# A change to a kernel

A Trainium2 kernel in raw Bass. Each change is traced through the code before it is run; then its result is given, and at the end why.

## The inputs

From the reference program:

~~~python
D_MODEL = 1024
BATCH = 1
SEQ = 512
DEPTH = 2
D_MIX = D_MODEL
W_CONV = D_MIX // 4
W_GLA = D_MIX // 4
W_MLA = D_MIX // 4
W_CFM = D_MIX // 4
SC_WIDTH = 3
GLA_HEADS = 4
GLA_DV = W_GLA // GLA_HEADS
GLA_DK = GLA_DV // 2
GLA_LOWRANK = 16
GLA_TAU = 16.0
GLA_CHUNK = 64
MLA_HEADS = 4
MLA_V_DIM = W_MLA // MLA_HEADS
MLA_NOPE = 64
MLA_ROPE = 32
MLA_Q_RANK = 256
MLA_KV_RANK = 128
ROPE_BASE = 10000.0
Q_BLOCK = 128
CFM_WIDTH = 31
D_FF = 2816
FFN_CONV_WIDTH = 3
DN_ALPHA = (2.0 * DEPTH) ** 0.25
DN_BETA = (8.0 * DEPTH) ** -0.25
EPS = 1e-5
SPLIT_SIZES = (
    W_CONV, W_CONV, W_CONV,
    GLA_HEADS * GLA_DK, GLA_HEADS * GLA_DK, W_GLA, W_GLA,
    GLA_LOWRANK, GLA_LOWRANK,
    MLA_Q_RANK, MLA_KV_RANK, MLA_ROPE,
    2 * W_CFM,
)
D_IN = sum(SPLIT_SIZES)
CHUNK = 64
N_MEM = 256
ROPE_THETA = 10000.0
LN_EPS = 1e-5
POOL_GROUPS = 4
POOL_GROUP_DIM = 128
POOL_WINDOWS = (2, 4, 8, 16)
POOL_WIDTH = POOL_GROUPS * POOL_GROUP_DIM
ATT_HEADS = 8
ATT_HEAD_DIM = 64
def setup_inputs(seed=0):
    out = dict(first_inputs(seed))
    for name, value in second_inputs(seed + 1).items():
        if name != "x":
            out[name + "_2"] = value
    return out
def setup_inputs(seed=0):
    import zlib
    import numpy as np
    out = dict(_drawn_inputs(seed))
    spreads = {}
    factors = {'b_gla_a': 5.862,
     'g_gla_head': 10.802,
     'g_mla_q': 5.06,
     'g_cfm_ln': 16.157,
     'b_cfm_ln': 11.242,
     'b_in_2': 6.198,
     'pool_scale_2': 8.989}
    for name, (base, spread) in spreads.items():
        noise = np.random.default_rng([zlib.crc32(name.encode()), seed]).standard_normal(out[name].shape)
        drawn = base * np.exp(spread * noise) if base else spread * noise
        out[name] = __import__('jax').numpy.asarray(drawn.astype(out[name].dtype))
    for name, factor in factors.items():
        out[name] = (out[name] * factor).astype(out[name].dtype)
    return out
~~~

## The kernel

This version passes the check below. Parts that the changes do not touch are left out, as marked.

~~~python
from contextlib import ExitStack
import concourse.bass as bass
from concourse import mybir
P = 128
S = 512
NT = S // P
D = 1024
KC = D // P
L = 2
F32 = mybir.dt.float32
F32R = mybir.dt.float32r
I32 = mybir.dt.int32
# ... lines 13 to 16 left out
ADD, SUB, MUL, MAX, MIN = ALU.add, ALU.subtract, ALU.mult, ALU.max, ALU.min
# ... lines 18 to 27 left out
MH, NOPE, ROPE, MD = 4, 64, 32, 96
R0 = NOPE
MLA_SCALE = MD ** -0.5
NE, NG = 16, 4
# ... lines 32 to 35 left out
K_ID, K_SWA, K_SWB, K_TRF, K_TRB, K_HEAD, K_BLK, K_FREQ, K_CNT, K_REV, K_TOK, K_BNO, K_END = (
# ... lines 37 to 40 left out
def shape_constants():
# ... lines 42 to 47 left out
    c[i ^ 32, K_SWB + i] = 1.0
# ... lines 49 to 68 left out
COUNTS = {
# ... lines 70 to 73 left out
    "h_st": (0, 0, 4),
# ... lines 75 to 95 left out
    "ga_mm": (0, 2, 0),
    "kd_tr": (0, 2, 0),
    "gla_scores": (0, 8, 0),
# ... lines 99 to 105 stand in the diff
    "at_tr": (0, 16, 32),
    "at_out": (0, 16, 32),
    "tok_tr": (0, 4, 4),
    "tile_sum": (0, 6, 3),
    "mem_tr": (0, 0, 4),
    "iw_tr": (0, 0, 1),
    "ix_s": (0, 0, 24),
    "m_s": (0, 0, 16),
    "m_t": (0, 0, 16),
    "m_o": (0, 0, 16),
    "a_ot": (0, 0, 4),
    "rt_tr": (0, 0, 1),
    "rt_rank": (0, 0, 1),
    "slot_mm": (0, 0, 1),
    "gb_ld": (2, 4, 4),
    "norm_sd": (4, 8, 8),
    "norm_hi": (8, 16, 16),
    "tab_sin": (1, 0, 0),
    "par_ld": (0, 13, 9),
    "proj_ev": (0, 16, 21),
# ... lines 126 to 151 left out
    "gt_sig": (0, 0, 25),
    "mg_hi": (0, 0, 8),
    "rb_ld": (0, 0, 4),
    "rt_sc": (0, 0, 1),
# ... lines 156 to 159 left out
    "gt_use": (0, 0, 26),
# ... lines 161 to 175 left out
    "head_rope": (0, 5, 13),
# ... lines 177 to 197 left out
    "mg_lo": (0, 0, 8),
    "rt_oh": (0, 0, 1),
    "be_ok": (0, 0, 1),
    "slot_oh": (0, 0, 1),
    "rt_dest": (0, 0, 1),
# ... lines 203 to 219 left out
    def __init__(self, name, sem, step=1):
        self.name, self.sem, self.step = name, sem, step
# ... lines 222 to 224 left out
    def at(self, lane, k):
        layer_is = self.counts[lane.block]
        if lane.block == 2 and self.paced:
            layer_is -= self.paced * TURN_MAX
            k = lane.past * self.paced + k
        return lane.layer * (layer_is * self.step) + (self.first[lane.block] + k) * self.step
    def up(self, lane):
        lane.raised[self] = lane.raised.get(self, 0) + 1
        return self.step
    def last(self, lane, back=0):
        k = lane.raised[self] - back
        if lane.turn is not None:
            k = lane.turn[1] * TURNS.get(lane.turn[0], {}).get(self.name, 0) + k
        return self.at(lane, k)
class Lane:
    def __init__(self, eng, began):
        self.eng, self.began = eng, began
# ... lines 242 to 261 left out
    def alone(self, value):
        value = self.eng.to_reg(value) if self.block else value
        self.eng.wait_ge(self.began, 1)
        return value
class Stream:
# ... lines 267 to 303 left out
    def load(self, sp, j, parts, turn=0, size=RAW):
        assert len(parts) == 2
        sp.eng.wait_ge(self.split, sp.alone(self.number(sp, j, turn, size) + 1))
        for dst, src in parts:
            sp.eng.dma_start(dst, src).then_inc(self.loaded[j % RAW], 16)
# ... lines 309 to 337 left out
class Feed:
# ... lines 339 to 356 left out
    def load(self, sp, n, src):
# ... lines 358 to 361 left out
        sp.eng.dma_start(dst, src).then_inc(self.loaded[n % self.RAW // 2], 16)
# ... lines 363 to 384 left out
def flat(ap):
    return ap.rearrange("p a b -> p (a b)")
def over(ap, shape):
    return ap.broadcast_to(shape)
def build(nc, t, out):
    ctx = ExitStack()
    with ctx:
# ... lines 392 to 395 left out
        def signal(name, step=1):
            return Signal(name, sem(name), step)
# ... lines 398 to 402 left out
        konst = sb("konst", [P, K_END])
        gb = sb("gb", [P, 2, D])
        cosA, sinA = sb("cosA", [P, S]), sb("sinA", [P, S])
        cosB, sinB = sb("cosB", [P, S]), sb("sinB", [P, S])
# ... lines 407 to 410 left out
        ones = sb("ones", [P, P])
# ... lines 412 to 418 left out
        ident = konst[:, K_ID:K_ID + P]
        bank = [ctx.enter_context(nc.psum_tensor(f"bank{i}", [P, S], F32)) for i in range(8)]
# ... lines 421 to 465 left out
        spare = flat(glu[:])[:, 0:NT * W]
# ... lines 467 to 471 left out
        ld, ld_x = signal("ld_start", 16), signal("ld_x", 16)
        v_step, a_step = signal("v_step"), signal("a_step")
        set_up = signal("set_up")
        tab_arg, tab_sin, tab_mm, tab_ev = signal("tab_arg"), signal("tab_sin"), signal("tab_mm"), signal("tab_ev")
        gb_ld = signal("gb_ld", 16)
        norm_var, norm_sd, norm_z = signal("norm_var"), signal("norm_sd"), signal("norm_z")
        tile_sum = signal("tile_sum")
        norm_tr, norm_hi, norm_lo = signal("norm_tr"), signal("norm_hi"), signal("norm_lo")
        par_ld = signal("par_ld", 16)
        par_tr, par_col = signal("par_tr"), signal("par_col")
        proj_ev = signal("proj_ev")
        ga_mm, la_part, la_x, gexp = signal("ga_mm"), signal("la_part"), signal("la_x"), signal("gexp")
        gv_ev = signal("gv_ev")
        rms_in, rms_sq, rms_mm, rms_rs = signal("rms_in"), signal("rms_sq"), signal("rms_mm"), signal("rms_rs")
        y_val, y_hi, y_lo = signal("y_val"), signal("y_hi"), signal("y_lo")
        cfm_mm, cfm_ln, c_done = signal("cfm_mm"), signal("cfm_ln"), signal("cfm_conv")
        kd_val, kd_tr, kd_ev = signal("kd_val"), signal("kd_tr"), signal("kd_ev")
        g_q, g_s, g_m, g_o, g_st, g_state, g_oev = (signal(n) for n in (
            "gla_q", "gla_scores", "gla_masked", "gla_out", "gla_kv", "gla_state", "gla_out_read"))
        tok_ms, tok_sd, tok_y, tok_tr, tok_hi, tok_lo = (signal(n) for n in (
            "tok_ms", "tok_sd", "tok_y", "tok_tr", "tok_hi", "tok_lo"))
        c_val, c_h, c_l = signal("c_val"), signal("c_h"), signal("c_l")
        head_ev, head_sw, head_rope, k_cp, v_ev = (signal(n) for n in (
# ... lines 495 to 502 left out
        def norm_v(V, n, last_unit, summed=None):
# ... lines 504 to 518 left out
            def variance(i):
                V.eng.wait_ge(v_step.sem, V.alone(v_step.last(V)))
                V.eng.bn_aggr(mv[:, i, :], flat(stats[:, i, :, :])).then_inc(norm_var.sem, norm_var.up(V))
# ... lines 522 to 572 left out
        def norm_a(A, n, held=True, rows_scaled=None):
# ... lines 574 to 634 left out
        def chunk(T, units, j, out_bank, cols=slice(0, P), turn=0, size=RAW, kc=KC, n=S, src=None, between=None):
# ... lines 636 to 664 left out
        GA, KR, CQ, CKV = SLOT[12], SLOT[12], SLOT[13], SLOT[15]
# ... lines 666 to 723 left out
        def rows_products(T, tile, first, count, held, x_hi, x_lo, late=None, order=None, ready=None):
# ... lines 725 to 781 left out
        def tensor1(T):
            pe = T.eng
            begun_units(T, LAST, 0)
            def projected(k):
# ... lines 786 to 791 left out
                elif k >= 14:
                    T.eng.wait_ge(proj_ev.sem, proj_ev.at(T, k))
                elif k >= 2:
                    T.eng.wait_ge(proj_ev.sem, proj_ev.at(T, k if k == 8 else k - 1))
# ... lines 796 to 807 left out
            def values(j):
                wh, wl = ring.weights(T, U_GV + j)
                if j == 0:
                    T.eng.wait_ge(v_ev.sem, v_ev.at(T, 2))
                    T.eng.wait_ge(head_rope.sem, head_rope.at(T, 5))
# ... lines 813 to 824 left out
            def dense_work():
                for what, k, _ in BEGUN:
# ... lines 827 to 830 left out
                    elif what == "mean":
                        T.eng.wait_ge(proj_ev.sem, proj_ev.at(T, 13))
# ... lines 833 to 848 left out
            def gla_scores(n):
# ... lines 850 to 855 left out
                pe.matmul(bank[B_GS][:], eqk[:, d, 1, c * P:c * P + P], flat(qbd[:]), start=True, stop=True).then_inc(g_s.sem, g_s.up(T))
# ... lines 857 to 878 left out
            T.eng.wait_ge(proj_ev.sem, proj_ev.at(T, 4))
# ... lines 880 to 892 left out
            def swap(r):
                if r >= 2:
                    T.eng.wait_ge(head_rope.sem, head_rope.at(T, r - 1))
                src = qh[0:MD, r, :] if r < MH else proj[0:MD, KR, :]
                pe.matmul(bank[4 + r % 2][0:MD, :], konst[0:MD, K_SWA:K_SWA + MD], src, start=True, stop=True).then_inc(head_sw.sem, head_sw.up(T))
# ... lines 898 to 909 left out
            T.eng.wait_ge(proj_ev.sem, proj_ev.at(T, 7))
# ... lines 911 to 954 left out
            T.eng.wait_ge(proj_ev.sem, proj_ev.at(T, 16))
# ... lines 956 to 980 left out
        def squares_a(A, srcs):
            for i, src in enumerate(srcs):
                A.eng.activation(sq[:, i, :], src, ACT.Square).then_inc(rms_sq.sem, rms_sq.up(A))
        def rstd_a(A, r, b, scale=1.0):
# ... lines 985 to 990 left out
        def gain_a(A, first, dst, src):
            for i in range(2):
                A.eng.wait_ge(y_val.sem, y_val.at(A, first + i + 1))
                A.eng.activation(xT_hi[:, dst + i, :], src[i], ACT.Copy, scale=col(G_BR + dst + i)).then_inc(y_hi.sem, y_hi.up(A))
# ... lines 995 to 1001 left out
        def scalar1(A):
# ... lines 1003 to 1021 left out
            def evicted(k):
                unit_done(U_OF[k])
                c = ORDER[k]
                act.activation(proj[:, SLOT[c], :], bank[CHUNK_BANK[k]][:], ACT.Sigmoid if c in (1, 3) else ACT.Copy).then_inc(proj_ev.sem, proj_ev.up(A))
# ... lines 1026 to 1031 left out
            A.eng.wait_ge(proj_ev.sem, proj_ev.last(A))
# ... lines 1033 to 1064 left out
            A.eng.wait_ge(head_rope.sem, head_rope.at(A, 5))
# ... lines 1066 to 1089 left out
            for n in range(17):
                if n:
# ... lines 1092 to 1094 left out
                    act.activation(flat(pT[(n - 1) % 2][:]), bank[B_TR][:], ACT.Copy).then_inc(at_te.sem, at_te.up(A))
# ... lines 1096 to 1155 left out
        def tap_of(i, s, tap):
            first = W_UP + 22 * (s % 2) + s // 2 + tap * 44
            return flat(pcol[:, first:].rearrange("p (n a) -> p n a", a=1)[:, bass.ds(i * 2, 1), :])
        def gain_v(V, first, dst, src):
            for i in range(2):
                V.eng.wait_ge(y_hi.sem, y_hi.at(V, first + i + 1))
                V.eng.scalar_tensor_tensor(xT_lo[:, dst + i, :], src[i], col(G_BR + dst + i),
                                                  xT_hi[:, dst + i, :].bitcast(F32), MUL, SUB).then_inc(y_lo.sem, y_lo.up(V))
        def tok_ms_v(V, w, src):
            V.eng.tensor_tensor(spare, flat(src[:]), flat(src[:]), MUL).then_inc(v_step.sem, v_step.up(V))
# ... lines 1166 to 1168 left out
        def tok_y_v(V, k, src):
# ... lines 1170 to 1172 left out
            V.eng.tensor_tensor(src[:], src[:], over(gst[:, 32:36].unsqueeze(2), [P, NT, W]), MUL).then_inc(tok_y.sem, tok_y.up(V))
# ... lines 1174 to 1179 left out
        def vector1(V):
# ... lines 1181 to 1188 left out
            def short_conv(i):
                c, hh, b = (proj[:, SLOT[x + i], :] for x in (6, 8, 4))
                V.eng.wait_ge(proj_ev.sem, proj_ev.at(V, POS[4 + i] + 1))
# ... lines 1192 to 1202 left out
            def conformer(count):
                for _ in range(min(count, len(taps))):
                    tap, i = taps.pop(0)
                    w = col(W_CF + 2 * tap + i)
                    if tap == 0:
                        V.eng.wait_ge(proj_ev.sem, proj_ev.at(V, POS[2 * i + 1] + 1))
# ... lines 1209 to 1229 left out
            for hh in range(MH + 1):
                r = qh[R0:MD, hh, :] if hh < MH else proj[R0:MD, KR, :]
                o = r if hh < MH else kh[R0:MD, 0, :]
                V.eng.wait_ge(head_sw.sem, head_sw.at(V, hh + 1))
                v.tensor_tensor(turn, bank[4 + hh % 2][R0:MD, :], sinA[R0:MD, :], MUL).then_inc(v_step.sem, v_step.up(V))
                v.tensor_tensor(r, r, cosA[R0:MD, :], MUL).then_inc(v_step.sem, v_step.up(V))
                V.eng.wait_ge(v_step.sem, v_step.last(V))
                v.tensor_tensor(o, r, turn, ADD).then_inc(head_rope.sem, head_rope.up(V))
                V.eng.wait_ge(head_rope.sem, head_rope.last(V))
            V.eng.wait_ge(la_part.sem, la_part.at(V, 4))
            for d in range(2):
                v.scalar_tensor_tensor(lax[:, d, :], lax[:, d, :], 0.0, qikd[:, d, 0, :], MIN, SUB).then_inc(v_step.sem, v_step.up(V))
                V.eng.wait_ge(v_step.sem, v_step.last(V))
                for c in range(NT):
                    cs = slice(c * P, c * P + P)
                    v.tensor_tensor_scan(eqk[:, d, 0, cs], ones[:], lax[:, d, cs], 0.0, MUL, ADD).then_inc(v_step.sem, v_step.up(V))
# ... lines 1246 to 1276 left out
            head = konst[:, K_HEAD:K_HEAD + GH].unsqueeze(2)
# ... lines 1278 to 1280 left out
            def gla_read(n):
# ... lines 1282 to 1291 left out
                elif n == 3:
                    v.memset(state[:], 0.0).then_inc(g_state.sem, g_state.up(V))
                    V.eng.wait_ge(g_state.sem, g_state.last(V))
            def gla_mask(n):
                d = n // 4
                if n % 4 != 3:
                    V.eng.wait_ge(g_st.sem, g_st.at(V, n + 1 if n < 4 else n))
                    v.tensor_tensor(stnew[:], bank[B_GKV][:, 0:W], konst[:, K_BLK:K_BLK + W], MUL).then_inc(v_step.sem, v_step.up(V))
                    V.eng.wait_ge(v_step.sem, v_step.last(V))
                V.eng.wait_ge(g_s.sem, g_s.at(V, n + 1))
                tri = konst[:, K_TRF + P * d:K_TRF + P * d + P].unsqueeze(1)
# ... lines 1303 to 1305 left out
            def gla_heads():
                og16 = flat(og[:]).rearrange("p (g n) -> p g n", n=GVD)
# ... lines 1308 to 1397 left out
        ROPED, POOL0, MQ_0 = 13, 13, 17
# ... lines 1399 to 1409 left out
        qk = s5("qk", [P, 8, S])
        vv = s5("vv", [P, NT, S])
        iq = s5("iq", [P, 4, S])
# ... lines 1413 to 1418 left out
        up = s5("up", [P, 4, S])
# ... lines 1420 to 1444 left out
        feed = Feed(sem, [wt[:, i, :] for i in range(Feed.RAW)],
                    *([w[:, i, :] for i in range(2)] + [flat(x[:, 4 + 2 * i:6 + 2 * i, :]) for i in range(2)]
# ... lines 1447 to 1454 left out
        oh = s7("oh", [P, 3, NT, NE])
# ... lines 1456 to 1469 left out
        work = [flat(mk[:, x:x + 2, :]) for x in (0, 2)]
        prow_b = vv[:, 0, 0:P]
        v_bias = mvv[:, 0, :]
        iwT = mvv[0:AH, 1, :]
        rel = [up[:, x, :] for x in range(2)]
# ... lines 1475 to 1481 stand in the diff
        h_dram = nc.dram_tensor("h_rows", (S, D), F32).ap()
        mem_tr, mem_hi, mem_lo, iw_fm, iw_tr, iw_ev, mk_ev, mv_ev, pool_hi, pool_lo = (signal(n) for n in (
            "mem_tr", "mem_hi", "mem_lo", "iw_fm", "iw_tr", "iw_ev", "mk_ev", "mv_ev", "pool_hi", "pool_lo"))
        ix_s, ix_rel, ix_use, a_sc, a_or, a_ot, a_oh, a_ol = (signal(n) for n in (
            "ix_s", "ix_rel", "ix_use", "a_sc", "a_or", "a_ot", "a_oh", "a_ol"))
        m_s, m_mx, m_p, m_t, m_te, m_o = (signal(n) for n in ("m_s", "m_mx", "m_p", "m_t", "m_te", "m_o"))
        gt_sig, gt_use, mg_hi, mg_lo, rt_sc, rt_oh, rt_rank, rt_dest, be_ok, rt_tr, slot_oh, slot_mm = (signal(n) for n in (
            "gt_sig", "gt_use", "mg_hi", "mg_lo", "rt_sc", "rt_oh", "rt_rank", "rt_dest", "be_ok", "rt_tr", "slot_oh", "slot_mm"))
        x_tr, x_hi, x_lo, act_h, h_val, h_tr, h_hi, h_lo, y_ev, yg_use = (signal(n) for n in (
# ... lines 1491 to 1497 stand in the diff
        OUT2_HOMES = [flat(x[:, c:c + 2, :]) for x, c in ((d_lo, 0), (d_lo, 2), (bm_lo, 0), (bm_lo, 2), (b_lo, 0), (b_lo, 2), (b_hi, 8), (b_hi, 10))]
        ring.hold(2, U2_OUT + 4, [U2_OUT - 1] * 4, OUT2_HOMES)
        def loads2(E):
# ... lines 1501 to 1505 left out
            def pairs(j0, src, c0):
                for j in range(4):
                    dst = ring.raw[(j0 + j) % RAW][:, :].rearrange("p (k n) -> p k n", k=2)
                    ring.load(E, j0 + j, [(dst[:, k:k + 1, :], src[:, 2 * j + k:2 * j + k + 1, c0:c0 + S]) for k in range(2)])
# ... lines 1510 to 1535 left out
            def expert_load(n):
                w, e, k = Feed.UNITS[n]
                if w < 2:
                    src = t[("w1_2", "w3_2")[w]][bass.ds(l, 1), e, :, :].rearrange("o (p k) n -> (o p) k n", p=P)[:, 2 * k:2 * k + 2, :]
                else:
                    src = t["w2_2"][bass.ds(l, 1), e, :, :].rearrange("o (k p) n -> (o p) k n", p=P)[:, k, :]
                feed.load(E, n, src)
            E.eng.wait_ge(mg_lo.sem, E.alone(mg_lo.at(E, KC)))
# ... lines 1544 to 1547 left out
            for i in range(NT):
                E.eng.wait_ge(norm_z.sem, E.alone(norm_z.at(E, i + 1)))
                sp.dma_start(h_dram[i * P:i * P + P, :], h[:, i, :]).then_inc(h_st.sem, h_st.up(E))
            for n in range(Feed.RAW, len(Feed.UNITS)):
                expert_load(n)
            E.eng.wait_ge(be_ok.sem, E.alone(be_ok.at(E, 1)))
# ... lines 1554 to 1556 left out
            with sp.Fori(0, NOV) as bb:
                E.loop("sp_moe", bb)
                with E.eng.If(bb < E.turns):
# ... lines 1560 to 1563 left out
                    for i in range(6):
                        if i < 4:
                            src = (w1, w3)[i // 2][bass.ds(le, 1), :, 4 * (i % 2):4 * (i % 2) + 4, :].rearrange("o p k n -> (o p) k n")
                            dst = wt[:, 2 * i:2 * i + 2, :].rearrange("p a (k n) -> p (a k) n", n=S)
                        else:
                            src = w2[bass.ds(le, 1), :, 2 * (i % 2):2 * (i % 2) + 2, :].rearrange("o p k n -> (o p) k n")
                            dst = wt[:, 2 * i:2 * i + 2, :]
                        sp.dma_start(dst, src).then_inc(ov_wt.sem, ov_wt.up(E))
                E.loop_end(NOV)
        def splits2(G):
# ... lines 1574 to 1584 left out
            G.eng.wait_ge(rt_dest.sem, G.alone(rt_dest.at(G, 1)))
            G.eng.wait_ge(h_st.sem, G.alone(h_st.at(G, 4)))
# ... lines 1587 to 1602 left out
            G.eng.wait_ge(be_ok.sem, G.alone(be_ok.at(G, 1)))
# ... lines 1604 to 1639 left out
        def tensor2(T):
            pe = T.eng
            begun_units(T, LAST, 0)
            def vectors_turned():
                T.eng.wait_ge(par_ld.sem, T.alone(par_ld.at(T, PAR2)))
# ... lines 1645 to 1651 stand in the diff
                        for m in range(2):
# ... lines 1653 to 1664 stand in the diff
                i, c = 1 + n // AH, n % AH // 2
                if n == 0:
                    T.eng.wait_ge(head_rope.sem, head_rope.at(T, 5))
# ... lines 1668 to 1670 left out
                for x, r in enumerate((slice(0, 64), slice(64, P))):
                    pe.matmul(bank[IX_BANK[x]][:, 0:(i + 1) * P], iq[r, c, i * P:i * P + P], ikd[r, 0:(i + 1) * P],
                              start=True, stop=True).then_inc(ix_s.sem, ix_s.up(T))
            for c in range(5):
                if c == 2:
                    vectors_turned()
                if c >= 3:
# ... lines 1678 to 1685 stand in the diff
            last.then_inc(ring.done, 1)
            for j in range(4):
                wh, wl = ring.weights(T, U2_V + j)
                for x, i in enumerate(V_ORDER):
                    if j == 0 and i < 2:
                        T.eng.wait_ge(proj_ev.sem, proj_ev.at(T, 4 + i))
                    for kk in range(2):
                        k, cs, n = 2 * j + kk, slice(i * P, i * P + P), slice(kk * S, kk * S + S)
# ... lines 1694 to 1702 stand in the diff
                    for i in range(NT):
                        last = pe.transpose(bank[7][:, AH * i:AH * i + AH], iwT[:, i * P:i * P + P], ident[0:AH, 0:AH])
                    last.then_inc(iw_tr.sem, iw_tr.up(T))
            for c in range(5, 21):
                if c < 8:
                    T.eng.wait_ge(gv_ev.sem, gv_ev.at(T, c - 4))
                else:
                    T.eng.wait_ge(proj_ev.sem, proj_ev.at(T, c - 2))
# ... lines 1711 to 1718 stand in the diff
            for j in range(4):
                if j >= 2:
                    T.eng.wait_ge(mk_ev.sem, mk_ev.at(T, j - 1))
                chunk(T, ring, U2_MK + j, bank[4 + j % 2], n=NM, src=tuple([m[:, k, :] for k in range(KC)] for m in (memT_hi, memT_lo)))
            wh, wl = (w[:, 0:S].rearrange("p (g e) -> p g e", g=4) for w in ring.weights(T, U2_PW))
            T.eng.wait_ge(proj_ev.sem, proj_ev.at(T, 21))
# ... lines 1725 to 1735 left out
            def gate_and_branch(f):
# ... lines 1737 to 1741 left out
                if f > 16:
                    T.eng.wait_ge(gt_use.sem, gt_use.at(T, f - 1))
                elif f:
                    T.eng.wait_ge(gt_sig.sem, gt_sig.at(T, f))
                yield from passes(u, KC, [xT_hi[:, k, :] for k in range(KC)], [xT_lo[:, k, :] for k in range(KC)], bank[gate][:])
                if 0 < f <= 16:
                    T.eng.wait_ge(gt_use.sem, gt_use.at(T, f))
# ... lines 1749 to 1799 left out
            for i in range(NT):
                fill(M_PIECES[18 + i])
                T.eng.wait_ge(m_or.sem, m_or.at(T, min(i + 3, 4)))
                if i >= 2:
                    T.eng.wait_ge(tok_lo.sem, tok_lo.at(T, i - 1))
                for c in range(4):
# ... lines 1806 to 1811 stand in the diff
                    nk = (i + 1) * P
                    if u:
                        T.eng.wait_ge(a_sc.sem, a_sc.at(T, 2 * u))
                    for x, r in enumerate((slice(0, 64), slice(64, P))):
                        last = pe.matmul(bank[2 + x][:, 0:nk], qk[r, n, i * P:i * P + P], qk[r, 4 + n, 0:nk], start=True, stop=True)
# ... lines 1817 to 1844 left out
            rows_products(T, 0, U2_OUT, KC, len(OUT2_HOMES) // 2, mT_hi, mT_lo, late=lambda: T.eng.wait_ge(gt_use.sem, gt_use.at(T, 24)),
                          ready=lambda k: T.eng.wait_ge(mg_lo.sem, mg_lo.at(T, k + 1)))
# ... lines 1847 to 1852 left out
                if half == 0:
                    turned_rows(T, NT - 1)
            last.then_inc(ring.done, 1)
            T.eng.wait_ge(rt_sc.sem, T.alone(rt_sc.at(T, 1)))
            for i in range(NT):
                last = pe.transpose(bank[2][:, NE * i:NE * i + NE], scT[:, i * P:i * P + P], ident[0:NE, 0:NE])
            last.then_inc(rt_tr.sem, rt_tr.up(T))
            T.eng.wait_ge(rt_oh.sem, rt_oh.at(T, 1))
            pe.matmul(bank[1][:, 0:NT * NE], konst[:, K_TRF:K_TRF + P], flat(oh[:, 2, :, :]), start=True, stop=True)
            pe.matmul(bank[1][:, NT * NE:2 * NT * NE], ones[:], flat(oh[:, 2, :, :]), start=True, stop=True).then_inc(rt_rank.sem, rt_rank.up(T))
            T.eng.wait_ge(slot_oh.sem, slot_oh.at(T, 1))
            for n in range(2 * NT):
                last = pe.matmul(bank[3][:, 0:NB + 1], slot_p[:, n, :], slot_b[:, n, :], start=n == 0, stop=n == 2 * NT - 1)
            last.then_inc(slot_mm.sem, slot_mm.up(T))
            def rows_turned(src):
                src = src[:].rearrange("p (c k) -> p k c", k=KC)
                for y in range(2):
                    for k in range(4):
                        last = pe.transpose(bank[y][:, k * P:k * P + P], src[:, 4 * y + k, :], ident)
                    yield last
# ... lines 1873 to 1929 left out
            T.eng.wait_ge(be_ok.sem, T.alone(be_ok.at(T, 1)))
            T.pace(pace)
            with pe.Fori(0, NOV) as bb:
                T.loop("t_moe", bb)
                with T.eng.If(bb < T.turns):
# ... lines 1935 to 1939 left out
                    for w in range(2):
                        for k in range(KC):
                            src = wt[:, 4 * w + k // 2, (k % 2) * S:(k % 2) * S + S]
                            last = pe.matmul(bank[2 + w][:], ov_xT[:, k, :], src, start=k == 0, stop=k == KC - 1)
# ... lines 1944 to 1956 left out
        def gt_sig_done(lane):
            return lane.raised.get(gt_sig, 0)
        def gt_use_done(lane):
            return lane.raised.get(gt_use, 0)
        def scalar2(A):
# ... lines 1962 to 1974 left out
            for m in range(2):
                act.dma_start(memrow[:, m, :], mem[:, m, :]).then_inc(rb_ld.sem, rb_ld.up(A))
            A.eng.wait_ge(par_col.sem, par_col.at(A, 1))
            pdest = [ikd[:]] + [iq[:, c, :] for c in range(4)] + [qk[:, 4 + c, :] for c in range(4)] + [qk[:, c, :] for c in range(4)] \
# ... lines 1979 to 1987 left out
            for c in range(21):
                if 5 <= c < SCORED:
                    for _ in range(12 if c == 5 else 4):
                        relu()
                A.eng.wait_ge(ring.done, ring.products(A, V_CH[c]))
# ... lines 1993 to 1998 stand in the diff
                if c >= 19:
                    if c == 19:
                        A.eng.wait_ge(ring.hi_made, A.alone(ring.hi_is(A, U2_MK - 1)))
                    ring.high(A, U2_MK + c - 19)
                if c == ROPED + 2:
# ... lines 2004 to 2024 left out
            def sigmoids(upto):
                for _ in range(upto - gt_sig_done(A)):
# ... lines 2027 to 2029 left out
                    if f >= 2:
                        A.eng.wait_ge(gt_use.sem, gt_use.at(A, f - 1))
                    act.activation(sg[f % 2][:], bank[gate_banks(f)[0]][:], ACT.Sigmoid, bias=col(B_GT + 8 * n + d)).then_inc(gt_sig.sem, gt_sig.up(A))
# ... lines 2033 to 2053 left out
            for u in range(NT * PAIRS + 3):
# ... lines 2055 to 2062 left out
                if 0 < u <= NT * PAIRS:
                    for k in (2 * u - 2, 2 * u - 1):
# ... lines 2065 to 2068 left out
                        act.activation(flat(apT[k % 2])[:, 0:nk], bank[4 + k % 2][:, 0:nk], ACT.Copy).then_inc(at_te.sem, at_te.up(A))
# ... lines 2070 to 2080 left out
            for k in range(KC):
                A.eng.wait_ge(gt_use.sem, gt_use.at(A, 17 + k if k < 2 else 24))
                act.activation(mT_hi[k], merged[k], ACT.Copy).then_inc(mg_hi.sem, mg_hi.up(A))
# ... lines 2084 to 2087 left out
            act.dma_start(rbias[:], over(t["router_bias_2"].rearrange("(o n) -> o n", o=1), [P, NE])).then_inc(rb_ld.sem, rb_ld.up(A))
            act.dma_start(row128[:], t["konst"][:, K_END:K_END + P]).then_inc(rb_ld.sem, rb_ld.up(A))
            A.eng.wait_ge(ring.done, ring.products(A, U2_R))
            act.activation(scT[:], bank[0][0:NE, :], ACT.Sigmoid).then_inc(rt_sc.sem, rt_sc.up(A))
# ... lines 2092 to 2095 left out
            def hidden_high(e):
                A.eng.wait_ge(h_tr.sem, h_tr.at(A, e + 1))
                act.activation(flat(hT_hi[:]), bank[4][:], ACT.Copy).then_inc(h_hi.sem, h_hi.up(A))
# ... lines 2099 to 2124 left out
            A.eng.wait_ge(be_ok.sem, A.alone(be_ok.at(A, 1)))
            A.pace(pace)
            with act.Fori(0, NOV) as bb:
                A.loop("a_moe", bb)
                with A.eng.If(bb < A.turns):
# ... lines 2130 to 2135 left out
                    act.activation(flat(ov_hT[:]), bank[4][:], ACT.Copy).then_inc(ov_read.sem, ov_read.up(A))
# ... lines 2137 to 2141 left out
            for ended in (x_hi, act_h, h_hi, y_ev, gt_sig):
                act.nop().then_inc(ended.sem, ended.up(A))
        def vector2(V):
# ... lines 2145 to 2148 left out
            def memory_low():
                for b in range(4):
                    V.eng.wait_ge(mem_hi.sem, mem_hi.at(V, b + 1))
                    v.tensor_tensor(memT_lo[:, 2 * b:2 * b + 2, :], bank[4 + b][:].rearrange("p (k m) -> p k m", k=2),
# ... lines 2153 to 2163 stand in the diff
                w, x = 2 << g4, up[:, g4, :]
                V.eng.wait_ge(proj_ev.sem, proj_ev.at(V, POOL0 + g4 + 1))
                cur, sh, k = x, 1, 0
                while sh < w:
                    nxt = work[k % 2]
# ... lines 2169 to 2174 left out
                v.tensor_tensor(cur[:, 0:16], cur[:, 0:16], konst[:, K_CNT + 16 * g4:K_CNT + 16 * g4 + 16], MUL).then_inc(v_step.sem, v_step.up(V))
# ... lines 2176 to 2206 left out
            v.tensor_scalar(flat(iwc), bank[7][:, 0:NT * AH], AH ** -0.5, None, MUL).then_inc(iw_ev.sem, iw_ev.up(V))
# ... lines 2208 to 2213 left out
            for c in range(5, ROPED):
# ... lines 2215 to 2236 left out
            def products(upto):
                for _ in range(upto - gt_use_done(V)):
# ... lines 2239 to 2241 left out
                    if f:
                        V.eng.wait_ge(gt_use.sem, gt_use.last(V))
                    V.eng.wait_ge(gt_sig.sem, gt_sig.at(V, f + 1))
                    V.eng.wait_ge(ring.done, ring.products(V, U2_G + 2 * f + 1))
                    if n == 0:
                        v.tensor_tensor(merged[d], sg[f % 2][:], br, MUL).then_inc(gt_use.sem, gt_use.up(V))
                    else:
                        v.tensor_tensor(br, sg[f % 2][:], br, MUL).then_inc(v_step.sem, v_step.up(V))
                        V.eng.wait_ge(v_step.sem, v_step.last(V))
                        v.tensor_tensor(merged[d], merged[d], br, ADD).then_inc(gt_use.sem, gt_use.up(V))
# ... lines 2252 to 2310 left out
            for k in range(KC):
                if k == 2:
                    products(len(GATED))
                V.eng.wait_ge(mg_hi.sem, mg_hi.at(V, k + 1))
                v.tensor_tensor(mT_lo[k], merged[k], mT_hi[k].bitcast(F32), SUB).then_inc(mg_lo.sem, mg_lo.up(V))
            norm_v(V, 0, U2_OUT + KC - 1)
            V.eng.wait_ge(rt_tr.sem, rt_tr.at(V, 1))
            v.tensor_copy(flat(rsc[:]), bank[2][:, 0:NT * NE]).then_inc(v_step.sem, v_step.up(V))
            V.eng.wait_ge(v_step.sem, v_step.last(V))
            V.eng.wait_ge(rb_ld.sem, rb_ld.at(V, 4))
            v.tensor_tensor(rbi[:], rsc[:], over(rbias[:].unsqueeze(1), [P, NT, NE]), ADD).then_inc(v_step.sem, v_step.up(V))
            V.eng.wait_ge(v_step.sem, v_step.last(V))
            b4 = flat(rbi[:]).rearrange("p (g x) -> p g x", x=4)
# ... lines 2324 to 2337 left out
            def first_best(hot, src, n):
                v.tensor_reduce(rbest[:, :, 0:1], src, AX.X, MAX).then_inc(v_step.sem, v_step.up(V))
                V.eng.wait_ge(v_step.sem, v_step.last(V))
                v.tensor_tensor(hot, src, over(rbest[:, :, 0:1], [P, NT, n]), ALU.is_equal).then_inc(v_step.sem, v_step.up(V))
                V.eng.wait_ge(v_step.sem, v_step.last(V))
                v.tensor_tensor(hot, hot, over(konst[:, K_REV:K_REV + n].unsqueeze(1), [P, NT, n]), MUL).then_inc(v_step.sem, v_step.up(V))
# ... lines 2344 to 2356 left out
            first_best(oh[:, 0, :, :], rbi[:], NE)
            v.scalar_tensor_tensor(rbi[:], oh[:, 0, :, :], 2 * HIDE, rbi[:], MUL, ADD).then_inc(v_step.sem, v_step.up(V))
            V.eng.wait_ge(v_step.sem, v_step.last(V))
            first_best(oh[:, 1, :, :], rbi[:], NE)
            v.tensor_tensor(oh[:, 2, :, :], oh[:, 0, :, :], oh[:, 1, :, :], ADD).then_inc(rt_oh.sem, rt_oh.up(V))
            V.eng.wait_ge(rt_oh.sem, rt_oh.last(V))
            V.eng.wait_ge(rt_rank.sem, rt_rank.at(V, 1))
            rank = bank[1][:, 0:NT * NE].rearrange("p (i e) -> p i e", i=NT)
            v.tensor_copy(rbi[:], bank[1][:, NT * NE:2 * NT * NE].rearrange("p (i e) -> p i e", i=NT)).then_inc(v_step.sem, v_step.up(V))
            V.eng.wait_ge(v_step.sem, v_step.last(V))
            for i in range(1, NT):
                v.tensor_tensor(rbi[:, i, :], rbi[:, i, :], rbi[:, i - 1, :], ADD).then_inc(v_step.sem, v_step.up(V))
                V.eng.wait_ge(v_step.sem, v_step.last(V))
# ... lines 2370 to 2377 left out
            v.tensor_tensor_scan(pend[:], ones[:, 0:NE], nblk[:], 0.0, MUL, ADD).then_inc(v_step.sem, v_step.up(V))
# ... lines 2379 to 2381 left out
            number = konst[:, K_BNO:K_BNO + NE]
# ... lines 2383 to 2390 left out
            for a in range(2):
                v.tensor_tensor(hot2[:], rtmp[:], oh[:, a, :, :], MUL).then_inc(v_step.sem, v_step.up(V))
# ... lines 2393 to 2408 left out
            for a in range(2):
                v.tensor_tensor(slot_b[:, NT * a:NT * a + NT, :], slot_b[:, NT * a:NT * a + NT, :],
                                       over(konst[:, K_TOK:K_TOK + NT].unsqueeze(2), [P, NT, NB + 1]), MUL).then_inc(v_step.sem, v_step.up(V))
            v.tensor_tensor(slot_p[:], over(d128[:].unsqueeze(2), [P, 2 * NT, P]),
                                   over(row128[:].unsqueeze(1), [P, 2 * NT, P]), ALU.is_equal).then_inc(slot_oh.sem, slot_oh.up(V))
            V.eng.wait_ge(slot_oh.sem, slot_oh.last(V))
            V.eng.wait_ge(slot_mm.sem, slot_mm.at(V, 1))
            v.tensor_copy(slots[:], bank[3][:, 0:NB + 1]).then_inc(rt_dest.sem, rt_dest.up(V))
            for n in range(Feed.SPLIT):
                feed.low(V, n)
            v.tensor_copy(desti[:], dest[:]).then_inc(v_step.sem, v_step.up(V))
            for a in range(2):
                v.tensor_tensor(rtmp[:], rsc[:], oh[:, a, :, :], MUL).then_inc(v_step.sem, v_step.up(V))
# ... lines 2422 to 2432 left out
            v.tensor_tensor(bcmp[:], over(pend[:].unsqueeze(1), [P, NOV, NE]),
                                   over(konst[:, K_BNO:K_BNO + NOV].unsqueeze(2), [P, NOV, NE]), ALU.is_le).then_inc(v_step.sem, v_step.up(V))
# ... lines 2435 to 2437 left out
            v.tensor_scalar(bei[:], bef[:], NE - 1.0, None, MIN).then_inc(be_ok.sem, be_ok.up(V))
# ... lines 2439 to 2443 left out
            def hidden_low(e):
                V.eng.wait_ge(h_hi.sem, h_hi.at(V, e + 1))
                v.tensor_tensor(flat(hT_lo[:]), bank[4][:], flat(hT_hi[:]).bitcast(F32), SUB).then_inc(h_lo.sem, h_lo.up(V))
# ... lines 2447 to 2461 left out
            V.eng.wait_ge(be_ok.sem, V.alone(be_ok.last(V)))
# ... lines 2463 to 2480 left out
            for ended in (x_lo, h_val, h_lo, gt_use, gt_use):
                v.nop().then_inc(ended.sem, ended.up(V))
        def finish(E):
# ... lines 2484 to 2487 left out
            E.eng.wait_ge(h_st.sem, h_st.at(E, NT))
# ... lines 2489 to 2493 left out
        def loads0(E):
# ... lines 2495 to 2498 left out
            sp.dma_start(konst[:], t["konst"][:, 0:K_END]).then_inc(ld.sem, ld.up(E))
            sp.dma_start(proj[0:N_ANGLES, 3, :], t["konst"][0:N_ANGLES, K_TURN:N_KONST]).then_inc(ld.sem, ld.up(E))
            for i in range(NT):
                sp.dma_start(h[:, i, :], x_rows[:, i, :]).then_inc(ld_x.sem, ld_x.up(E))
        def gpsimd0(G):
# ... lines 2504 to 2508 left out
            g.memset(ones[:], 1.0).then_inc(set_up.sem, set_up.up(G))
# ... lines 2510 to 2528 left out
        def scalar0(A):
# ... lines 2530 to 2533 left out
            for n, tab in enumerate((sinA, cosA, sinB, cosB)):
# ... lines 2535 to 2537 left out
        def vector0(V):
# ... lines 2539 to 2543 left out
            freq, quarter, half_pi = (konst[0:N_ANGLES, K_FREQ + k:K_FREQ + k + 1] for k in range(3))
# ... lines 2545 to 2603 left out
def kernel(**inputs):
# ... lines 2605 to 2609 left out
    for name in INPUTS + ["konst"]:
        a = shape_constants() if name == "konst" else np.ascontiguousarray(inputs[name])
# ... lines 2612 to 2617 left out
~~~

## The check

Each version is built for the chip and then run in the instruction-level simulator with its race detector on. The run must end, and the outputs must be finite and agree with the reference within bounds. A version can fail by a data race, a semaphore race, a deadlock, NaN or inf, wrong values, a read of memory that it has not written, or a refusal by the build. The simulator fills memory that was never written with NaN and refuses most reads of bytes that still belong to an earlier tile.

## Change 1, to the kernel above

~~~diff
--- before.py
+++ after.py
@@ -99,7 +99,8 @@
     "gla_kv": (0, 6, 0),
     "gla_out": (0, 8, 0),
     "rms_mm": (0, 5, 0),
-    "head_sw": (0, 5, 13),
+    "head_sw": (0, 5, 0),
+    "turn_ld": (0, 0, 52),
     "at_scores": (0, 16, 16),
     "cfm_mm": (0, 1, 0),
     "cfm_conv": (0, 1, 0),
@@ -1475,7 +1476,7 @@
         mem_p, mem_pT = ([mem_pp[:, x + y, :] for x in range(2)] for y in (0, 2))
         apT = [gb[:, 0, x * S:x * S + S].rearrange("p (x t) -> p x t", t=P) for x in range(2)]
         otok = gb[:, 1, 0:S]
-        ikd, turned = cosA, sinA
+        ikd, turned = cosA, [sinA[:], *work]
         sg = [cosA, sinA]
         merged = [(iq, up)[k // 4][:, k % 4, :] for k in range(KC)]
         mT_hi, mT_lo = ([b_hi[:, x + k, :] if k < 2 else xT[:, k, :] for k in range(KC)] for x, xT in ((0, xT_hi), (2, xT_lo)))
@@ -1491,7 +1492,7 @@
             "x_tr", "x_hi", "x_lo", "act_h", "h_val", "h_tr", "h_hi", "h_lo", "y_ev", "yg_use"))
         ov_begin, ov_products, ov_read, ov_val = (signal(n) for n in ("ov_begin", "ov_products", "ov_read", "ov_val"))
         ov_wt, ov_x, ov_st = (signal(n, 16) for n in ("ov_wt", "ov_x", "ov_st"))
-        h_st, rb_ld = (signal(n, 16) for n in ("h_st", "rb_ld"))
+        h_st, rb_ld, turn_ld = (signal(n, 16) for n in ("h_st", "rb_ld", "turn_ld"))
         PAR2 = 9
         xb_ld, y_st, y_last, yg_sc = signal("xb_ld", 16), signal("y_st", 16), signal("y_last", 16), signal("yg_sc")
         ygl = [signal(f"yg_ld{i}", 16) for i in range(NT)]
@@ -1645,7 +1646,6 @@
                 pe.transpose(bank[7][:, 0:NROWS], prow_b[0:NROWS, :], ident[0:NROWS, 0:NROWS]).then_inc(par_tr.sem, par_tr.up(T))
             def memory_turned():
                 T.eng.wait_ge(rb_ld.sem, T.alone(rb_ld.at(T, 2)))
-                T.eng.wait_ge(head_rope.sem, head_rope.at(T, ROPED))
                 T.eng.wait_ge(ix_rel.sem, ix_rel.at(T, 3 * AH))
                 for b in range(4):
                     for k in range(2):
@@ -1653,12 +1653,6 @@
                             last = pe.transpose(bank[4 + b][:, k * NM + m * P:k * NM + m * P + P],
                                                 memrow[:, m, (2 * b + k) * P:(2 * b + k + 1) * P], ident)
                     last.then_inc(mem_tr.sem, mem_tr.up(T))
-            def swap(r):
-                T.eng.wait_ge(proj_ev.sem, proj_ev.at(T, r + 1))
-                if r >= 2:
-                    T.eng.wait_ge(head_rope.sem, head_rope.at(T, r - 1))
-                src = ikd[:] if r == 0 else iq[:, r - 1, :] if r < 5 else qk[:, r - 1, :] if r < 9 else qk[:, r - 9, :]
-                pe.matmul(bank[4 + r % 2][:], konst[:, K_SWB:K_SWB + P], src, start=True, stop=True).then_inc(head_sw.sem, head_sw.up(T))
             scored = iter(range(0, 3 * AH, 2))
             def index_scores():
                 n = next(scored)
@@ -1678,8 +1672,6 @@
                     T.eng.wait_ge(proj_ev.sem, proj_ev.at(T, c - 2))
                 if c >= SPLIT:
                     chunk(T, ring, V_CH[c], bank[c % 3])
-                if c >= 2:
-                    swap(c - 2)
             wh, wl = (w[:, 0:64].rearrange("p (k c) -> p k c", k=KC) for w in ring.weights(T, U2_IW))
             for k in range(KC):
                 last = triple(pe, bank[7][0:AH, :], wh[:, k, :], wl[:, k, :], xT_hi[:, k, :], xT_lo[:, k, :], k == 0, k == 7)
@@ -1694,9 +1686,7 @@
                         last = triple(pe, bank[i][:], xT_hi[:, k, cs], xT_lo[:, k, cs], wh[:, n], wl[:, n], k == 0, k == 7)
                     if x == NT - 1:
                         last.then_inc(ring.done, 1)
-                    if j == 0 and x % 2:
-                        swap(3 + x // 2)
-                    elif (j, x) in ((1, 1), (2, 0), (2, 2), (3, 1)):
+                    if (j, x) in ((1, 1), (2, 0), (2, 2), (3, 1)):
                         index_scores()
                 if j == 0:
                     T.eng.wait_ge(iw_fm.sem, T.alone(iw_fm.at(T, 1)))
@@ -1711,8 +1701,6 @@
                 if c < SCORED:
                     index_scores()
                 chunk(T, ring, V_CH[c], bank[c % 3], between=index_scores if c < SCORED else None)
-                if 7 <= c < ROPED + 2:
-                    swap(c - 2)
                 if c == ROPED + 2:
                     memory_turned()
             T.eng.wait_ge(mem_lo.sem, mem_lo.at(T, 4))
@@ -1806,6 +1794,7 @@
                     last = pe.transpose(bank[6 + i % 2][:, c * P:c * P + P], om[:, i, c * P:c * P + P], ident)
                 last.then_inc(tok_tr.sem, tok_tr.up(T))
             T.eng.wait_ge(tok_lo.sem, tok_lo.at(T, 4))
+            T.eng.wait_ge(head_rope.sem, head_rope.at(T, ROPED))
             for u in range(NT * PAIRS + 3):
                 if u < NT * PAIRS:
                     i, n = u // PAIRS, u % PAIRS
@@ -1993,6 +1982,12 @@
                 if POOL0 <= c < MQ_0:
                     A.eng.wait_ge(ix_use.sem, ix_use.at(A, 3 * AH))
                 act.activation(pdest[c], bank[c % 3][:], ACT.Identity, bias=col(COL_OF[c])).then_inc(proj_ev.sem, proj_ev.up(A))
+                if c < ROPED:
+                    A.eng.wait_ge(proj_ev.sem, A.alone(proj_ev.last(A)))
+                    if c >= len(turned):
+                        A.eng.wait_ge(head_rope.sem, head_rope.at(A, c - len(turned) + 1))
+                    for q in range(0, P, 32):
+                        act.dma_start(turned[c % len(turned)][q:q + 32, :], pdest[c][q ^ 32:(q ^ 32) + 32, :]).then_inc(turn_ld.sem, turn_ld.up(A))
                 if c == 4:
                     A.eng.wait_ge(ring.done, ring.products(A, U2_IW))
                     act.activation(iwT, bank[7][0:AH, :], ACT.Identity, bias=pcol[0:AH, IW:IW + 1]).then_inc(iw_fm.sem, iw_fm.up(A))
@@ -2153,11 +2148,12 @@
                                            memT_hi[:, 2 * b:2 * b + 2, :].bitcast(F32), SUB).then_inc(mem_lo.sem, mem_lo.up(V))
             def rope(r):
                 x = ikd[:] if r == 0 else iq[:, r - 1, :] if r < 5 else qk[:, r - 1, :] if r < 9 else qk[:, r - 9, :]
-                V.eng.wait_ge(head_sw.sem, head_sw.at(V, r + 1))
-                v.tensor_tensor(turned[:], bank[4 + r % 2][:], sinB[:], MUL).then_inc(v_step.sem, v_step.up(V))
+                y = turned[r % len(turned)]
+                V.eng.wait_ge(turn_ld.sem, V.alone(turn_ld.at(V, 4 * r + 4)))
+                v.tensor_tensor(y, y, sinB[:], MUL).then_inc(v_step.sem, v_step.up(V))
                 v.tensor_tensor(x, x, cosB[:], MUL).then_inc(v_step.sem, v_step.up(V))
                 V.eng.wait_ge(v_step.sem, v_step.last(V))
-                v.tensor_tensor(x, x, turned[:], ADD).then_inc(head_rope.sem, head_rope.up(V))
+                v.tensor_tensor(x, x, y, ADD).then_inc(head_rope.sem, head_rope.up(V))
                 if r + 1 < ROPED:
                     V.eng.wait_ge(head_rope.sem, V.alone(head_rope.last(V)) if r in (8, 10) else head_rope.last(V))
             def pool(g4):
~~~

### Trace

1. The diff, in order.
 - `COUNTS`: `head_sw` drops from 13 to 0 in the last column, and `turn_ld` gets 52 there.
 - `turned`: from `sinA` to `[sinA[:], *work]`. That is three buffers; the two `work` views cover `mk[:, 0:2, :]` and `mk[:, 2:4, :]`.
 - `turn_ld` is created as one signal with step 16.
 - `memory_turned`: loses its wait for `head_rope` at `ROPED`.
 - `tensor2`: the `swap` helper and its three call sites go (matmuls into banks 4 and 5).
 - `tensor2`: a wait for `head_rope` at `ROPED` is added before the attention loop.
 - `scalar2`: four DMAs per chunk c < 13, from `pdest[c]` to `turned[c % 3]`, on the ACT queue.
 - `rope(r)`: reads and multiplies `y = turned[r % 3]` in place of the bank.

2. Counts. `ROPED` is 13, and four DMAs for each of c = 0..12 give 52, which equals `"turn_ld": (0, 0, 52)`. No printed line of the new `tensor2` raises `head_sw`, so its 0 agrees. `tensor1`'s `swap` still runs r = 0..4, and its 5 stays. In units, `at` multiplies by step 16, so `turn_ld.at(V, 4 * r + 4)` is 64(r+1) above the lane's base.

3. Does the DMA compute what the matmul did? The constant is `c[i ^ 32, K_SWB + i] = 1.0`, so output partition i took input partition i^32. The DMAs for q = 0, 32, 64, 96 read from 32, 0, 96, 64. For q = 0, destination rows 0:32 get source rows 32:64. Same permutation, partitions only in dim 0. Values agree.

4. Operand legality. In `rope`, `y` and `sinB[:]` are both SBUF and start at partition 0, as are `x` and `y`, so no pair of inputs starts in different quadrants. `y` has 512 columns if `mk` has 256 per row; `pool` already uses these buffers as `nxt` beside the 512-column `up[:, g4, :]`. The DMAs are issued from `act`, are plain, and lie in SBUF at both ends. A cast would not be allowed on this queue. The dtypes of `qk`, `iq` and `mk` are in omitted lines; the printed allocations name none, as for `cosA` and `sinA`, so nothing points to a cast.

5. Is the DMA's source complete? The activation raises `proj_ev`, then `A.eng.wait_ge(proj_ev.sem, A.alone(proj_ev.last(A)))` stands before the DMAs. That orders the read of `pdest[c]` after the write, through the semaphore rather than queue order.

6. Is `turned` reused safely? For c = 0, 1, 2 there is no wait and three distinct buffers. For c = 3 the wait is `head_rope` at 1, meaning rope(0) has finished with buffer 0. For c = 7 it is 5 (rope(4), buffer 1); for c = 12 it is 10 (rope(9), buffer 0). The reuse is ordered, provided each rope truly ran after its own DMAs.

7. Can the ACT waits deadlock? At c = 5 ACT runs `relu` 12 times; these need index scores, whose first waits for `head_rope` at 5, that is rope(4). The DMAs of c = 4 are issued before, and rope(4) needs only `turn_ld` and the chain of ropes. At c = 7 the wait is for rope(4) again. Nothing printed makes an early rope wait for a later ACT chunk. The order of ropes in vector2 is partly omitted, so this rests on the printed lines.

8. Removed waits on PE. Banks 4 and 5 no longer receive swaps, so `memory_turned` has no rope read of them to await; it keeps `ix_rel` at `3 * AH`. Attention's reads of `qk` are now covered by the added `head_rope` wait. The index scores keep the wait at 5, which covers `ikd` and `iq` (r = 0..4). Closed by these lines.

9. What does a wait on `turn_ld` prove? Every DMA carries `.then_inc(turn_ld.sem, turn_ld.up(A))`, one semaphore for all 52. For rope(0) the vector wait is 64. ACT at c = 0 issues four DMAs; at c = 1 it waits only for its own `proj_ev`, `ring.done` and whatever is in the omitted lines, then issues four more. Nothing printed makes ACT wait for `turn_ld` or for rope(0) before c = 1 or c = 2. So up to 12 DMAs can be in flight, with 192 increments headed for one semaphore.

10. Can 64 be reached without DMA set 0 complete? The Trainium skill's page on DMA bandwidth and descriptors says that a DMA's semaphore counts the separate completions of up to 16 engines, that completion is not FIFO per issuing engine, and that two DMAs in flight on one semaphore let the later one fill the earlier one's count. Set 1's increments can therefore make up the 64 while a part of set 0 is still moving. Then `v.tensor_tensor(y, y, sinB[:], MUL)` reads unfinished bytes of `sinA`, and `v.tensor_tensor(x, x, cosB[:], MUL)` overwrites the DMA's source.

11. A middle trip: rope(6) waits for 448. ACT at c = 7 needs only `head_rope` ≥ 5 and at c = 8 only ≥ 6, which is rope(5). So sets 7 and 8 can both be outstanding while set 6 has not landed. For the last, rope(12) waits for 832, the total, and is exact, as is rope(4)'s wait for 320, since set 5 is issued behind the relus of c = 5, which need `head_rope` at 5. Eleven of the thirteen waits are ambiguous.

12. Does another line order the sets? `proj_ev` concerns activations, and `head_rope` permits a lead of up to two sets. Four DMAs inside one set sharing a semaphore would be harmless, since the wait takes their sum; the fault is between sets. Elsewhere the code gives in-flight slots their own semaphores: `self.loaded[j % RAW]` and `ygl = [signal(f"yg_ld{i}", 16) for i in range(NT)]`. `turn_ld` has no such split by `c % 3`.

13. Remaining place: the first write to `mk` now comes from a DMA at c = 1, earlier than `pool`. Which earlier buffers lie under `mk` is in omitted lines, so nothing is concluded from it. `pool` itself writes `work` only after waiting for chunk POOL0 + g4; its place relative to the last ropes on V is also omitted, though both run on V.

14. Weighing. The permutation, counts, buffer reuse and removed PE waits hold as far as printed. The fault is the single DMA semaphore across three buffers in flight: rope's wait can be met by increments of a later set. It exists from rope(0) on and is a matter of ordering, so the race detector should meet it even where the simulated timing leaves the values right. The accompanying data race on `turned` follows from it. The forecast is a semaphore race on `turn_ld`.

Verdict before the run: it fails with a semaphore race (chance of passing: 12 in 100).

### Result

The version failed with a semaphore race.

~~~text
SemaphoreRace: DVE (I-18452) waits for semaphore $247 turn_ld >= 64, which can be met by Activation (I-14554) (incremented it to 16), Activation (I-14555) (incremented it to 32), Activation (I-14556) (incremented it to 48), Activation (I-14557) (incremented it to 64) and also by Activation (I-14556) (incremented it to 48), Activation (I-14557) (incremented it to 64), Activation (I-14566) (incremented it to 80), Activation (I-14567) (incremented it to 96): on hardware the wait may pass after either.
~~~

## Trying a fix

Steps 9 and 10 found it: rope(0)'s wait for 64 counts I-14554 to I-14557, the set of c = 0, but I-14566 and I-14567 of c = 1 can replace the first two. Making ACT await all earlier sets orders the increments without extra semaphores.

~~~diff
--- before.py
+++ after.py
@@ -1985,4 +1985,6 @@
                 if c < ROPED:
                     A.eng.wait_ge(proj_ev.sem, A.alone(proj_ev.last(A)))
+                    if c:
+                        A.eng.wait_ge(turn_ld.sem, A.alone(turn_ld.at(A, 4 * c)))
                     if c >= len(turned):
                         A.eng.wait_ge(head_rope.sem, head_rope.at(A, c - len(turned) + 1))
~~~

Before set c, ACT waits for 64c above the lane's base, so its increments follow all those that rope(c - 1) counts. The total stays 52, the three buffers stay, and the DMAs awaited need nothing further, so no cycle arises. The remaining risk is a hidden fault: earlier writes to sinA and work, or the removed head_rope wait in memory_turned, may meet users in left-out lines. Passing is more likely than not. Chance of passing: 69 in 100.

The patched version failed with a data race.

~~~text
PsumBankConflict: PSUM bank conflict (core 0): PE WRITE(bank2) and the earlier Activation READ(bank2) both use PSUM bank 2, partitions 0-31, and nothing orders them: the earlier instruction is Activation instruction #725 and engine PE is only synchronized with Activation instructions through #720. Two engines may not access one 2048-byte PSUM bank within the same 32-partition quadrant at the same time, reads included and whether or not their bytes overlap (here partitions 0-127 on Activation and 0-127 on PE): the bank is one single-ported RAM per partition and the hardware does not arbitrate. On trn2 the NEFF runs to completion and NRT reports TRAINIUM_NC_ERROR_TYPE_PSUM_COLLISION (NRT_EXEC_COMPLETED_WITH_ERR, code 1004), a colliding read can return corrupted data and a colliding Activation or DVE write is mostly dropped; measured for every pairing of a PE write, an Activation read or write and a DVE read or write in one block, clean across quadrants and across banks. Order the two with a semaphore wait, or put them on different banks. (neuron-cc's scheduler fences such pairs, in a p
~~~

### A second try, on top of the first

The semaphore race is gone; a data race it hid now shows. PE writes bank 2 while Activation instruction #725 reads it; PE is ordered only through #720. That read is likely the activation of c = 2: four DMAs of c = 1 fit between the numbers. PE's loop stops at proj_ev 2, since c = 4 waits for c - 2. The V products then write bank[i], and the printed wait covers i < 2 only, with 4 and 5. Bank 2 needs proj_ev 3, which the removed swap(2) awaited at c = 4; V_ORDER likely starts with 2. The change set it off by deleting that call. The repair extends the wait to i = 2: 3 + (i + 1) % 3 gives 4, 5 and 3. Later chunks wait for gv_ev or c - 2, which cover their banks.

~~~diff
--- before.py
+++ after.py
@@ -1680,6 +1680,6 @@
                 wh, wl = ring.weights(T, U2_V + j)
                 for x, i in enumerate(V_ORDER):
-                    if j == 0 and i < 2:
-                        T.eng.wait_ge(proj_ev.sem, proj_ev.at(T, 4 + i))
+                    if j == 0 and i < 3:
+                        T.eng.wait_ge(proj_ev.sem, proj_ev.at(T, 3 + (i + 1) % 3))
                     for kk in range(2):
                         k, cs, n = 2 * j + kk, slice(i * P, i * P + P), slice(kk * S, kk * S + S)
~~~

PE will write bank 2 only after proj_ev 3, which follows the read by the activation of c = 2. That activation needs only chunk 2 and the DMA sets before it, so no cycle arises, and no count changes. The other removed swaps and the removed head_rope wait may also have ordered something in left-out lines, notably before memory_turned writes banks 4 to 7. That keeps the forecast guarded, but passing is likelier. Chance of passing: 68 in 100.

The patched version passed the check.

The pass confirms both patches together: the wait on earlier sets ends the semaphore race, and `3 + (i + 1) % 3` the bank 2 race; nothing was run on a chip. The first adds more order than needed: the three buffers stay, but sets of DMAs no longer overlap and ACT waits for each before the next. That `gv_ev` covers the later banks and that `V_ORDER` starts with 2 are guesses at left-out lines; that #725 is the activation of c = 2 is inferred from the instruction numbers.

## Why change 1 failed

The rule comes from the message and from the Trainium skill's DMA page: an increment that a wait for a count does not count must be ordered after that wait or after the increments that it counts, and DMAs in flight together on one semaphore have neither order. Before the change `head_sw` was raised by matmuls, which PE completes in program order, so a count stood for one swap.

The second run adds a rule: two engines that use the same PSUM bank within the same 32-partition quadrant need an order between them, reads included and whether or not their bytes overlap. A wait in front of one matmul also protects what the same engine writes afterwards.

A chip can be harmed: the DMA page reports stale data on trn2 from such sharing. This kernel on a chip: not run.

The trace in hindsight. Steps 9 to 11 decided the first fault; 64, 192, 448, 832 and eleven ambiguous waits recount correctly. Step 8 is false in treating the removed swaps as a matter of "Banks 4 and 5" and ending "Closed by these lines": `swap(2)` also held `proj_ev.at(T, r + 1)`, and the run after the first try met the bank that it had covered. The patched version restores that wait. Step 14 repeats the slip: "removed PE waits hold". Steps 7, 9 and 13 rested on left-out lines. The first result settles that nothing unseen separates chunks 0 and 1. Step 12 points to a semaphore per buffer; the patched version shows that a wait for all earlier sets also orders the increments, at the price of overlap between sets.

To carry over. When copies on a DMA queue replace matmuls and fill several buffers ahead, check that each buffer in flight has its own semaphore, that each set waits for the sets before it, or that each wait counts everything in flight on its semaphore. For every removed matmul, list what else its waits protected, such as the next write to a PSUM bank.
